# A change to a kernel

A Trainium2 kernel in Tile for eight cores. Each change is traced through the code before it is run; then its result is given, and at the end why.

## The inputs

From the reference program:

~~~python
D_MODEL = 1024
BATCH = 1
SEQ = 1024
DEPTH = 1
D_MIX = D_MODEL
ML_HEADS = 4
ML_DH = 96
ML_W = ML_HEADS * ML_DH
ML_CHUNK = 64
ML_CONV = 4
SB_HEADS = 6
SB_DH = 64
SB_W = SB_HEADS * SB_DH
SB_BLOCK = 128
S5_GROUP_CH = 16
S5_W = D_MIX - ML_W - SB_W
S5_GROUPS = S5_W // S5_GROUP_CH
S5_STATE = 64
S5_DT_MIN = 1e-3
S5_DT_MAX = 1e-1
D_FF = 2816
FFN_CONV = 3
EPS = 1e-6
IN_WIDTHS = (2 * ML_W, ML_W, ML_W, 2 * ML_HEADS, SB_W, SB_W, SB_W, S5_W)
N_IN = 4 * ML_W + 2 * ML_HEADS + 3 * SB_W + S5_W
kernel_name = 'hymba_style_mlstm_stickbreak_s5_hybrid'
_first_inputs = setup_float32
_narrow_inputs = setup_float32
~~~

The reference program's inputs, by name, type and shape, before any split over the cores:

~~~text
x: bfloat16 [1, 1024, 1024]
norm_mix_g: bfloat16 [1, 1024]
w_in: bfloat16 [1, 1024, 2952]
ml_conv_w: bfloat16 [1, 4, 768]
ml_conv_b: bfloat16 [1, 768]
ml_gate_b: bfloat16 [1, 8]
ml_out_g: bfloat16 [1, 4, 96]
sb_q_g: bfloat16 [1, 64]
sb_k_g: bfloat16 [1, 64]
sb_out_g: bfloat16 [1, 6, 64]
s5_a_re: bfloat16 [1, 16, 64]
s5_a_im: bfloat16 [1, 16, 64]
s5_log_dt: bfloat16 [1, 16]
s5_b_re: bfloat16 [1, 16, 64, 16]
s5_b_im: bfloat16 [1, 16, 64, 16]
s5_c_re: bfloat16 [1, 16, 16, 64]
s5_c_im: bfloat16 [1, 16, 16, 64]
s5_d: bfloat16 [1, 16, 16]
s5_glu_w: bfloat16 [1, 256, 256]
s5_glu_b: bfloat16 [1, 256]
s5_out_g: bfloat16 [1, 256]
w_out: bfloat16 [1, 1024, 1024]
norm_ffn_g: bfloat16 [1, 1024]
ffn_w_up: bfloat16 [1, 1024, 5632]
ffn_conv_w: bfloat16 [1, 3, 2816]
ffn_w_down: bfloat16 [1, 2816, 1024]
~~~

## The kernel

This version passes the check below. Parts that the changes do not touch are left out, as marked.

~~~python
import math
import concourse.bass as bass
from concourse import mybir
from contextlib import ExitStack
from concourse.masks import make_identity
F32 = mybir.dt.float32
BF = mybir.dt.bfloat16
AF = mybir.ActivationFunctionType
OP = mybir.AluOpType
AX = mybir.AxisListType
CORES = [list(range(8))]
EPS = 1e-6
def input_shard_spec():
    ax = ("core_a", "core_b", "hbm")
    return {k: (None, ax) for k in ("s5_a_re", "s5_a_im", "s5_log_dt", "s5_b_re", "s5_b_im", "s5_c_re", "s5_c_im", "s5_d")}
def kernel(tc, ins, outs):
    nc = tc.nc
    V, A, G, T, S = nc.vector, nc.scalar, nc.gpsimd, nc.tensor, nc.sync
    pid_s = S.partition_id()
    pid_a = A.partition_id()
    pid_a = A.partition_id()
    pid_v = V.partition_id()
    with (
        nc.allow_low_precision("bf16 operands"),
        nc.allow_non_contiguous_dma("weight slices"),
        tc.sbuf_pool(name="c", bufs=1) as C,
        tc.sbuf_pool(name="w", bufs=1) as W,
        tc.psum_pool(name="ps", bufs=1) as PS,
        ExitStack() as stL,
        ExitStack() as ES,
        ExitStack() as stE,
    ):
        E = stE.enter_context(tc.sbuf_pool(name="e", bufs=1))
        L = stL.enter_context(tc.sbuf_pool(name="l", bufs=1, side="right"))
        def big(shape, dt=F32):
            return PS.tile(shape, dt, tag="big", bufs=2, name="big")
        def sm(shape, dt=F32):
            return PS.tile(shape, dt, tag="sm", bufs=4, name="sm")
        x = ins["x"]
        w_in = ins["w_in"][0]
        stG = E.tile([8, 128], BF, name="stG")
        stA = E.tile([32, 128], BF, name="stA")
        stB = W.tile([128, 128], BF, name="stB")
        V.memset(stA[:], 0.0)
        V.memset(stB[:], 0.0)
        xts = [E.tile([128, 2, 1024], BF, name=f"xt{i}") for i in range(4)]
        wc = E.tile([128, 8, 296], BF, name="wc")
        wh = E.tile([128, 8, 224], BF, name="wh")
        ldt = C.tile([1, 2], BF, name="ldt")
        bnat = E.tile([128, 2, 16], BF, name="bnat")
        cnat = E.tile([32, 2, 64], BF, name="cnat")
        gqk = L.tile([128, 2, 64], BF, name="gqk")
        gb = L.tile([128, 8], BF, name="gb")
        glw = W.tile([128, 2, 256], BF, name="glw")
        glb = W.tile([1, 256], BF, name="glb")
        hm_s = pid_s // 2
        hm_a = pid_a // 2
        hs_s = pid_s % 6
        def wcol(off, n):
            return w_in[:, bass.ds(off, n) if not isinstance(off, int) else slice(off, off + n)].rearrange("(k p) n -> p k n", p=128)
        def rows(ap):
            return ap.rearrange("(r c) -> r c", c=128)
        def xsrc(i):
            return x[0, i * 256:(i + 1) * 256, :].rearrange("(t p) n -> p t n", p=128)
        wt_src = [(wc[:, :, 8 + i * 64:72 + i * 64], wcol(hs_s * 64 + (1544 + 384 * i), 64)) for i in range(3)]
        wt_src += [(wc[:, :, 200 + i * 48:248 + i * 48], wcol(pid_s * 48 + (768 + 384 * i), 48)) for i in range(2)]
        wt_src += [(wc[:, :, 0:8], wcol(1536, 8))]
        wh_src = [(wh[:, :, i * 96:96 + i * 96], wcol(hm_s * 96 + 384 * i, 96)) for i in range(2)]
        wh_src += [(wh[:, :, 192:224], wcol(pid_s * 32 + 2696, 32))]
        cwv = ins["ml_conv_w"][0].rearrange("k (a c) -> k a c", a=2)[:, :, bass.ds(hm_s * 96, 96)]
        cbv = ins["ml_conv_b"][:, :].rearrange("k (a c) -> k a c", a=2)[:, :, bass.ds(hm_s * 96, 96)]
        stC = E.tile([5, 2, 96], BF, name="stC")
        small = [(stA[1:2, :], ins["s5_a_re"][:, :, :].rearrange("a g p -> a (g p)")),
                 (stA[2:3, :], ins["s5_a_im"][:, :, :].rearrange("a g p -> a (g p)")),
                 (ldt[:], ins["s5_log_dt"][:, :]),
                 (stA[3:4, 0:32], ins["s5_d"][:, :, :].rearrange("a g p -> a (g p)")),
                 (stC[0:4], cwv), (stC[4:5], cbv)]
        for i, (bn, cn) in enumerate((("s5_b_re", "s5_c_re"), ("s5_b_im", "s5_c_im"))):
            small.append((bnat[:, i, :], ins[bn][0].rearrange("g p h -> (g p) h")))
            small.append((cnat[:, i, :], ins[cn][0].rearrange("g h p -> (g h) p")))
        late = [(gqk[:, 0, :], ins["sb_q_g"][0].partition_broadcast(128)),
                (gqk[:, 1, :], ins["sb_k_g"][0].partition_broadcast(128)),
                (gb[:], ins["ml_gate_b"][0].partition_broadcast(128)),
                (stB[0:8, :], rows(ins["norm_ffn_g"][0, :])),
                (stB[8:11, :], rows(ins["ml_out_g"][0].rearrange("h d -> (h d)"))),
                (stB[11:14, :], rows(ins["sb_out_g"][0].rearrange("h d -> (h d)"))),
                (stB[14:16, :], rows(ins["s5_out_g"][0])),
                (stB[16:82, :], ins["ffn_conv_w"][0].rearrange("k (f c) -> (k f) c", c=128)),
                (glw[:], ins["s5_glu_w"][0].rearrange("(k p) n -> p k n", p=128)),
                (glb[:], ins["s5_glu_b"][:, :])]
        sx = [tc.alloc_semaphore(f"sx{i}") for i in range(4)]
        sg, swt, swh, ssm, slt = [tc.alloc_semaphore(n) for n in ("sg", "swt", "swh", "ssm", "slt")]
        done = {(sx[i], 16): [xts[i]] for i in range(4)}
        done[(sg, 16)] = [stG]
        done[(swt, 16 * 6)] = [wc]
        done[(swh, 16 * 3)] = [wh]
        done[(ssm, 16 * len(small))] = [stA, stC, ldt, bnat, cnat]
        done[(slt, 16 * len(late))] = [gqk, gb, stB, glw, glb]
        with tc.tile_critical(done=done, name="loads"):
            A.dma_start(out=xts[0][:], in_=xsrc(0)).then_inc(sx[0], 16)
            A.dma_start(out=stG[:], in_=rows(ins["norm_mix_g"][0, :])).then_inc(sg, 16)
            for o, src in wt_src:
                S.dma_start(out=o, in_=src).then_inc(swt, 16)
            S.dma_start(out=xts[1][:], in_=xsrc(1)).then_inc(sx[1], 16)
            for o, src in small:
                S.dma_start(out=o, in_=src).then_inc(ssm, 16)
            for o, src in wh_src:
                S.dma_start(out=o, in_=src).then_inc(swh, 16)
            for i in (2, 3):
                S.dma_start(out=xts[i][:], in_=xsrc(i)).then_inc(sx[i], 16)
            for o, src in late:
                S.dma_start(out=o, in_=src).then_inc(slt, 16)
        idb = C.tile([128, 128], BF, name="idb")
        make_identity(nc, idb[:])
        idf = C.tile([128, 128], F32, name="idf")
        V.tensor_copy(idf[:], idb[:])
        nidf = C.tile([128, 128], F32, name="nidf")
        V.tensor_scalar(out=nidf[:], in0=idb[:], scalar1=-1.0, scalar2=None, op0=OP.mult)
        ones = C.tile([128, 128], F32, name="ones")
        V.memset(ones[:], 1.0)
        onesb = C.tile([1, 128], BF, name="onesb")
        V.memset(onesb[:], 1.0)
        nones = C.tile([128, 128], BF, name="nones")
        V.memset(nones[:], -1.0)
        mhalf = C.tile([128, 16], F32, name="mhalf")
        V.memset(mhalf[:], -0.5)
        kvi = E.tile([128, 145], mybir.dt.int32, name="kvi")
        G.iota(kvi[:, 0:9], pattern=[[1, 9]], base=0, channel_multiplier=0)
        G.iota(kvi[:, 9:17], pattern=[[-1, 8]], base=7, channel_multiplier=0)
        G.iota(kvi[:, 17:145], pattern=[[1, 128]], base=0, channel_multiplier=0)
        kv = E.tile([128, 145], F32, name="kv")
        V.tensor_copy(kv[:], kvi[:])
        gm = E.tile([128, 2], F32, name="gm")
        V.memset(gm[:], 0.0)
        V.memset(gm[0:64, 0:1], 1.0)
        V.memset(gm[64:128, 1:2], 1.0)
        tri = C.tile([128, 128], F32, name="tri")
        G.memset(tri[:], 1.0)
        G.affine_select(out=tri[:], in_=tri[:], compare_op=OP.is_ge, fill=0.0, base=0, pattern=[[1, 128]], channel_multiplier=-1)
        ntri = C.tile([128, 128], BF, name="ntri")
        G.memset(ntri[:], -1.0)
        G.affine_select(out=ntri[:], in_=ntri[:], compare_op=OP.is_gt, fill=0.0, base=0, pattern=[[-1, 128]], channel_multiplier=1)
        ninc = C.tile([128, 128], BF, name="ninc")
        G.memset(ninc[:], -1.0)
        G.affine_select(out=ninc[:], in_=ninc[:], compare_op=OP.is_ge, fill=0.0, base=0, pattern=[[1, 128]], channel_multiplier=-1)
        smask = C.tile([128, 128], BF, name="smask")
        G.memset(smask[:], 0.0)
        G.affine_select(out=smask[:], in_=smask[:], compare_op=OP.is_gt, fill=-30000.0, base=0, pattern=[[1, 128]], channel_multiplier=-1)
        cmask = C.tile([128, 128], BF, name="cmask")
        G.memset(cmask[:], 0.0)
        G.affine_select(out=cmask[:], in_=cmask[:], compare_op=OP.is_ge, fill=-30000.0, base=0, pattern=[[1, 128]], channel_multiplier=-1)
        def rstd(out, ss, n, scale, eps=EPS):
            tmp = C.tile([128, 16], F32, tag="rstdt", name="rstdt", bufs=4)
            G.tensor_scalar(out=tmp[:, :n], in0=ss, scalar1=scale, scalar2=eps, op0=OP.mult, op1=OP.add)
            G.tensor_tensor(out=out, in0=tmp[:, :n], in1=mhalf[:, :n], op=OP.pow)
        def params_g():
            pg = sm([128, 8], BF)
            T.transpose(pg[:], stG[:], idb[0:8, 0:8])
            V.tensor_copy(prmg[:], pg[:])
        def wscale(w):
            for k in range(8):
                V.tensor_scalar(out=w[:, k, :], in0=w[:, k, :], scalar1=prmg[:, k:k + 1], scalar2=None, op0=OP.mult)
        prmg = C.tile([128, 8], F32, name="prmg")
        prmc = C.tile([96, 2, 8], F32, name="prmc")
        prm = C.tile([128, 32], F32, name="prm")
        sp_ = E.tile([128, 24], F32, name="sp_")
        c_ = lambda i: sp_[:, i:i + 1]
        lre, ardt, ft, f8 = c_(0), c_(1), c_(2), c_(3)
        aim = prm[:, 2:3]
        mag = L.tile([128, 17], F32, name="mag")
        trg = L.tile([128, 2, 145], F32, name="trg")
        snt, cst = trg[:, 0, 17:145], trg[:, 1, 17:145]
        dt_ = E.tile([128, 1], F32, name="dt_")
        def params_s5():
            V.tensor_copy(stA[0:1, :].rearrange("p (g c) -> p g c", g=2), ldt[:].unsqueeze(2).to_broadcast([1, 2, 64]))
            pp = sm([128, 32], BF)
            T.transpose(pp[:], stA[:], idb[0:32, 0:32])
            V.tensor_copy(prm[:], pp[:])
            pc = sm([96, 2, 8], BF)
            for i in range(2):
                T.transpose(pc[:, i, 0:5], stC[:, i, :], idb[0:5, 0:5])
            V.tensor_copy(prmc[:, :, 0:5], pc[:, :, 0:5])
            A.activation(dt_[:], prm[:, 0:1], AF.Exp)
        def params_s5b():
            V.tensor_scalar(out=lre, in0=prm[:, 1:2], scalar1=-1e-4, scalar2=None, op0=OP.min)
            V.tensor_tensor(out=ardt, in0=lre, in1=dt_[:], op=OP.mult)
            V.tensor_scalar(out=ft, in0=aim, scalar1=dt_[:, 0:1], scalar2=1.0 / (2 * math.pi), op0=OP.mult, op1=OP.mult)
            MAGIC = 12582912.0
            V.tensor_scalar(out=f8, in0=ft, scalar1=8.0, scalar2=None, op0=OP.mult)
            V.tensor_scalar(out=c_(4), in0=f8, scalar1=MAGIC, scalar2=MAGIC, op0=OP.add, op1=OP.subtract)
            V.tensor_tensor(out=f8, in0=f8, in1=c_(4), op=OP.subtract)
            ang = E.tile([128, 2, 145], F32, name="ang")
            V.tensor_scalar(out=ang[:, 0, 0:17], in0=kv[:, 0:17], scalar1=ft, scalar2=None, op0=OP.mult)
            V.tensor_scalar(out=ang[:, 0, 17:145], in0=kv[:, 17:145], scalar1=f8, scalar2=None, op0=OP.mult)
            V.tensor_scalar(out=ang[:, 1, :], in0=ang[:, 0, :], scalar1=0.25, scalar2=None, op0=OP.add)
            rnd = L.tile([128, 2, 145], F32, tag="sp1", name="rnd")
# ... lines 197 to 200 left out
        xT = E.tile([128, 8, 1024], BF, name="xT")
        ssx = E.tile([128, 8], F32, name="ssx")
        rx_ = E.tile([128, 8], F32, name="rx_")
        pe = L.tile([128, 8, 136], F32, tag="pe", name="pe")
        vt = L.tile([128, 8, 160], BF, name="vt")
        vv = L.tile([128, 8, 49], BF, name="vv")
        V.memset(vv[:, :, 48:49], 1.0)
        sv = vt[:, :, 0:64]
        qraw = E.tile([96, 1027], BF, name="qraw")
        kraw = E.tile([96, 1027], BF, name="kraw")
        V.memset(qraw[:, 0:3], 0.0)
        V.memset(kraw[:, 0:3], 0.0)
        ut = E.tile([32, 1024], BF, name="ut")
        dg = E.tile([96, 2, 4, 96], BF, name="dg")
        qT = L.tile([96, 1024], BF, name="qT")
        kT = L.tile([96, 1024], BF, name="kT")
        qss = L.tile([128, 16], F32, name="qss")
        qrs = L.tile([128, 16], F32, name="qrs")
        hl = L.tile([128, 2, 8, 2, 64], BF, tag="hl", name="hl")
        sqT = L.tile([128, 1024], BF, tag="sqT", name="sqT")
        skT = L.tile([128, 1024], BF, tag="skT", name="skT")
        gqb = L.tile([128, 64], F32, name="gqb")
        def ssq(t):
            jk = L.tile([128, 1024], BF, tag="sp0", name="jk")
            A.activation(jk[:], xts[t // 2][:, t % 2, :], AF.Square, accum_out=ssx[:, t:t + 1])
            rstd(rx_[:, t:t + 1], ssx[:, t:t + 1], 1, 1.0 / 1024)
        def trp(t):
            tp = sm([128, 8, 128], BF)
            for k in range(8):
                T.transpose(tp[:, k, :], xts[t // 2][:, t % 2, k * 128:(k + 1) * 128], idb[:])
            V.tensor_copy(xT[:, :, t * 128:(t + 1) * 128], tp[:])
        def tokproj(t):
            pt = sm([128, 296])
            for k in range(8):
                T.matmul(pt[:], lhsT=xT[:, k, t * 128:(t + 1) * 128], rhs=wc[:, k, 0:296], start=(k == 0), stop=(k == 7))
            V.tensor_scalar(out=pe[:, t, :], in0=pt[:, 0:136], scalar1=rx_[:, t:t + 1], scalar2=None, op0=OP.mult)
            A.activation(vt[:, t, 0:160], pt[:, 136:296], AF.Copy, scale=rx_[:, t:t + 1])
        rbcs = [None, None]
        pjs = [None, None]
        def rbm(h):
            rb = sm([128, 512])
            for t in range(4):
                T.matmul(rb[:, t * 128:(t + 1) * 128], lhsT=rx_[:, h * 4 + t:h * 4 + t + 1].to_broadcast([128, 128]), rhs=idf[:], start=True, stop=True)
            rbcs[h] = L.tile([128, 512], F32, tag="sp2", name="rbc")
            A.copy(rbcs[h][:], rb[:])
        def chA(h):
            hs = slice(h * 512, (h + 1) * 512)
            pj = pjs[h] = big([128, 2, 512])
            for k in range(8):
                T.matmul(pj[:, 0, :], lhsT=wh[:, k, 96:224], rhs=xT[:, k, hs], start=(k == 0), stop=(k == 7))
            for k in range(8):
                T.matmul(pj[0:96, 1, :], lhsT=wh[:, k, 0:96], rhs=xT[:, k, hs], start=(k == 0), stop=(k == 7))
        def chE(h):
            pj, rbc = pjs[h], rbcs[h]
            hs = slice(h * 512, (h + 1) * 512)
            V.tensor_tensor(out=ut[:, hs], in0=pj[96:128, 0, :], in1=rbc[96:128, :], op=OP.mult)
            V.tensor_tensor(out=kraw[:, 3 + h * 512:515 + h * 512], in0=pj[0:96, 0, :], in1=rbc[0:96, :], op=OP.mult)
            V.tensor_tensor(out=qraw[:, 3 + h * 512:515 + h * 512], in0=pj[0:96, 1, :], in1=rbc[0:96, :], op=OP.mult)
        def conv(h):
            hs = slice(h * 512, (h + 1) * 512)
            for i, (src, dst) in enumerate(((kraw, kT), (qraw, qT))):
                cp = sm([96, 512])
                for j in range(4):
                    T.matmul(cp[:], lhsT=dg[:, 1 - i, j, :], rhs=src[:, h * 512 + j:h * 512 + j + 512], start=(j == 0), stop=(j == 3))
                A.activation(dst[:, hs], cp[:], AF.Silu, bias=prmc[:, 1 - i, 4:5])
        qkv = pe[:, :, 8:136].rearrange("p t (a d) -> p t a d", a=2)
        qrv = qrs[:].rearrange("p (t a) -> p t a", a=2)
        def sbn(h):
            ts = slice(h * 4, h * 4 + 4)
            qsq = L.tile([128, 4, 128], F32, tag="sp1", name="qsq")
            A.activation(qsq[:], pe[:, ts, 8:136], AF.Square)
            V.tensor_reduce(out=qss[:, h * 8:h * 8 + 8], in_=qsq[:].rearrange("p t (a d) -> p (t a) d", a=2), axis=AX.X, op=OP.add)
            rstd(qrs[:, h * 8:h * 8 + 8], qss[:, h * 8:h * 8 + 8], 8, 1.0 / 64)
        def sbe1(h):
            ts = slice(h * 4, h * 4 + 4)
            qf = L.tile([128, 4, 64], F32, tag="sp3", name="qf")
            V.tensor_tensor(out=qf[:], in0=qkv[:, ts, 0, :], in1=qrv[:, ts, 0:1].to_broadcast([128, 4, 64]), op=OP.mult)
            G.tensor_tensor(out=hl[:, 1, ts, 0, :], in0=qkv[:, ts, 1, :], in1=qrv[:, ts, 1:2].to_broadcast([128, 4, 64]), op=OP.mult)
            G.tensor_copy(hl[:, 1, ts, 1, :], hl[:, 1, ts, 0, :])
            V.tensor_tensor(out=qf[:], in0=qf[:], in1=gqb[:].unsqueeze(1).to_broadcast([128, 4, 64]), op=OP.mult)
            V.tensor_copy(hl[:, 0, ts, 0, :], qf[:])
            V.tensor_tensor(out=hl[:, 0, ts, 1, :], in0=qf[:], in1=hl[:, 0, ts, 0, :], op=OP.subtract)
        def sbt(h):
            qtp = sm([128, 2, 4, 128], BF)
            for a in (1, 0):
                for t in range(4):
                    T.transpose(qtp[:, a, t, :], hl[:, a, h * 4 + t].rearrange("p a d -> p (a d)"), idb[:])
            hs = slice(h * 512, (h + 1) * 512)
            A.copy(skT[:, hs], qtp[:, 1].rearrange("p a b -> p (a b)"))
            V.tensor_copy(sqT[:, hs], qtp[:, 0].rearrange("p a b -> p (a b)"))
        eps1 = C.tile([128, 2], F32, name="eps1")
        V.memset(eps1[:, 0:1], EPS)
        V.memset(eps1[:, 1:2], 4 * EPS)
        def rstd2(out, ss, n, scale, e=0):
            tmp = C.tile([128, 16], F32, tag="rstdt", name="rstdt", bufs=4)
            A.activation(tmp[:, :n], ss, AF.Sqrt, scale=scale, bias=eps1[:, e:e + 1])
            V.reciprocal(out, tmp[:, :n])
        pw = E.tile([128, 2, 17], F32, name="pw")
        pim, pre = pw[:, 0, :], pw[:, 1, :]
        bb = E.tile([128, 2, 32], F32, name="bb")
        bpad = E.tile([128, 2, 7, 32], BF, name="bpad")
        V.memset(bpad[:], 0.0)
        cb = E.tile([128, 2, 32], F32, name="cb")
        cbn = E.tile([128, 2, 32], F32, name="cbn")
        ee = E.tile([128, 2, 8, 32], BF, name="ee")
        cl = L.tile([128, 2, 16, 32], BF, name="cl")
        V.memset(cl[:, :, 0:7, :], 0.0)
        et = L.tile([128, 2, 2, 128], BF, name="et")
        mt = L.tile([128, 2, 256], BF, name="mt")
        dgd = L.tile([32, 32], BF, name="dgd")
        U = L.tile([128, 2, 128], BF, name="U")
        uv = ut[:].rearrange("p (n t) -> p t n", t=8)
        def s5a():
# ... lines 314 to 330 left out
            bm = E.tile([128, 2, 2, 16], F32, name="bm")
# ... lines 332 to 334 left out
            tb = E.tile([128, 2, 32], F32, name="tb")
# ... lines 336 to 339 left out
        def s5c():
            cst2 = E.tile([32, 2, 2, 64], BF, name="cst2")
            V.tensor_copy(cst2[:], cnat[:].unsqueeze(2).to_broadcast([32, 2, 2, 64]))
            cps = sm([128, 2, 32], BF)
            for i in range(2):
                T.transpose(cps[:, i, :], cst2[:, i].rearrange("p a b -> p (a b)"), idb[0:32, 0:32])
            V.tensor_tensor(out=cb[:].rearrange("p i (g h) -> p i g h", g=2), in0=cps[:].rearrange("p i (g h) -> p i g h", g=2),
                            in1=gm[:].unsqueeze(1).unsqueeze(3).to_broadcast([128, 2, 2, 16]), op=OP.mult)
            V.tensor_scalar(out=cbn[:], in0=cb[:], scalar1=-1.0, scalar2=None, op0=OP.mult)
        def cmul(out_re, out_im, off, n, z, zi_):
            tm = [E.tile([128, 9, 32], F32, tag="cm", bufs=3, name="cm") for _ in range(4)]
            pr = pre[:, off:off + n].unsqueeze(2).to_broadcast([128, n, 32])
            pi = pim[:, off:off + n].unsqueeze(2).to_broadcast([128, n, 32])
            zb = lambda q, i: q[:, i, :].unsqueeze(1).to_broadcast([128, n, 32])
            a, b, c, d = [t[:, :n, :] for t in tm]
            G.tensor_tensor(out=a, in0=pr, in1=zb(z, 0), op=OP.mult)
            G.tensor_tensor(out=b, in0=pi, in1=zb(z, 1), op=OP.mult)
            G.tensor_tensor(out=out_re, in0=a, in1=b, op=OP.subtract)
            G.tensor_tensor(out=c, in0=pr, in1=zb(zi_, 1), op=OP.mult)
            G.tensor_tensor(out=d, in0=pi, in1=zb(zi_, 0), op=OP.mult)
            G.tensor_tensor(out=out_im, in0=c, in1=d, op=OP.add)
        def s5e():
            etp = sm([128, 2, 2, 128], BF)
            for i in range(2):
                for h in range(2):
                    T.transpose(etp[:, i, h, :], ee[:, i, h * 4:h * 4 + 4, :].rearrange("p a b -> p (a b)"), idb[:])
            V.tensor_copy(et[:], etp[:])
        def s5m():
            for h in range(2):
                mp = sm([128, 256])
                n = 0
                for m in range(4):
                    tp = h * 4 + m
                    for i in range(2):
                        T.matmul(mp[:], lhsT=bpad[:, i, 3 - m:7 - m, :].rearrange("p a b -> p (a b)"),
                                 rhs=cl[:, i, 7 - tp:15 - tp, :].rearrange("p a b -> p (a b)"), start=(n == 0), stop=(n == 7))
                        n += 1
                A.copy(mt[:, h, :], mp[:])
        def ucopy():
            for t in range(8):
                o = U[32 * (t % 4):32 * (t % 4) + 32, t // 4, :]
                (V.tensor_copy if t % 2 else A.copy)(o, uv[:, t, :])
        utL = L.tile([32, 1024], BF, tag="utL", name="utL")
        og = L.tile([128, 8, 48], BF, name="og")
        hm_v = pid_v // 2
        gi = L.tile([128, 8], F32, name="gi")
        gf = L.tile([128, 8], F32, name="gf")
        gbs = L.tile([128, 2], F32, name="gbs")
        prmB = C.tile([128, 82], F32, name="prmB")
        nlf = L.tile([128, 8], F32, name="nlf")
        nle = L.tile([128, 9], F32, name="nle")
        nb = L.tile([128, 8], F32, name="nb")
        at = L.tile([128, 8], F32, name="at")
        loc = L.tile([8, 128], F32, name="loc")
        car = L.tile([1, 9], F32, name="car")
        crb = L.tile([128, 9], F32, name="crb")
        Mt = L.tile([128, 8], F32, name="Mt")
        ex = L.tile([128, 4, 8], F32, name="ex")
        V.memset(nle[:, 0:1], 0.0)
        V.memset(car[:, 0:1], 0.0)
        def gate0():
            V.tensor_copy(gi[:].unsqueeze(2), pe[:, :, bass.ds(hm_v, 1)])
            V.tensor_copy(gf[:].unsqueeze(2), pe[:, :, bass.ds(hm_v + 4, 1)])
            V.tensor_copy(gbs[:, 0:1], gb[:, bass.ds(hm_v, 1)])
            V.tensor_scalar(out=gbs[:, 1:2], in0=gb[:, bass.ds(hm_v + 4, 1)], scalar1=-1.0, scalar2=None, op0=OP.mult)
            A.activation(nlf[:], gf[:], AF.Softplus, scale=-1.0, bias=gbs[:, 1:2])
            V.tensor_tensor_scan(out=nle[:, 1:9], data0=ones[:, 0:8], data1=nlf[:], initial=0.0, op0=OP.mult, op1=OP.add)
        def gate1():
            nbp = sm([128, 8])
            T.matmul(nbp[:], lhsT=tri[:], rhs=nlf[:], start=True, stop=False)
            T.matmul(nbp[:], lhsT=ones[:], rhs=nle[:, 0:8], start=False, stop=True)
            V.tensor_copy(nb[:], nbp[:])
            V.scalar_tensor_tensor(out=at[:], in0=gi[:], scalar=gbs[:, 0:1], in1=nb[:], op0=OP.add, op1=OP.add)
        def gate2():
            atp = sm([8, 128])
            T.transpose(atp[:], at[:], idf[:])
            V.tensor_tensor_scan(out=loc[:], data0=ones[0:8, :], data1=atp[:], initial=0.0, op0=OP.mult, op1=OP.max)
        def gate3():
            lst = sm([1, 8])
            T.transpose(lst[:], loc[:, 127:128], idf[0:8, 0:8])
            V.tensor_tensor_scan(out=car[:, 1:9], data0=ones[0:1, 0:8], data1=lst[:], initial=0.0, op0=OP.mult, op1=OP.max)
        def gate4():
            crp = sm([128, 2, 16])
            T.matmul(crp[:, 0, 0:9], lhsT=ones[0:1, :], rhs=car[:], start=True, stop=True)
            T.transpose(crp[:, 1, 0:8], loc[:], idf[0:8, 0:8])
            V.tensor_copy(crb[:], crp[:, 0, 0:9])
            V.tensor_tensor(out=Mt[:], in0=crp[:, 1, 0:8], in1=crb[:, 0:8], op=OP.max)
            V.tensor_tensor(out=ex[:, 0], in0=at[:], in1=crb[:, 1:9], op=OP.subtract)
            V.tensor_tensor(out=ex[:, 1], in0=crb[:, 0:8], in1=Mt[:], op=OP.subtract)
            V.tensor_tensor(out=ex[:, 2], in0=nb[:], in1=Mt[:], op=OP.subtract)
            V.tensor_tensor(out=ex[:, 3], in0=crb[:, 0:8], in1=crb[:, 1:9], op=OP.subtract)
        wz = C.tile([128, 128], BF, name="wz")
        V.memset(wz[:], 0.0)
        def warm(n):
            wp = sm([128, 4, 128])
            for i in range(n):
                T.matmul(wp[:], lhsT=wz[:, 0:128], rhs=wz[:].unsqueeze(1).to_broadcast([128, 4, 128]), start=True, stop=True)
        MS = ES.enter_context(tc.manual_schedule(engines={mybir.EngineType.PE, mybir.EngineType.Activation, mybir.EngineType.DVE, mybir.EngineType.Pool, mybir.EngineType.SP}))
        xown = W.tile([128, 1024], BF, name="xown")
        S.dma_start(out=xown[:], in_=x[0, bass.ds(pid_s * 128, 128), :])
        wo = []
        for n in range(2):
            won = W.tile([128, 8, 512], BF, tag=f"wo{n}", name=f"wo{n}")
            S.dma_start(out=won[:], in_=ins["w_out"][0, :, n * 512:(n + 1) * 512].rearrange("(k p) n -> p k n", p=128))
            wo.append(won)
        wug = W.tile([128, 8, 2816], BF, name="wug")
        wup = ins["ffn_w_up"][0].rearrange("(k p) n -> p k n", p=128)
        for c in range(4):
            S.dma_start(out=wug[:, :, c * 704:(c + 1) * 704], in_=wup[:, :, c * 704:(c + 1) * 704])
        warm(8)
        trp(0)
        trp(1)
# ... lines 452 to 476 left out
        V.tensor_scalar(out=gqb[:], in0=gqk[:, 0, :], scalar1=0.125, scalar2=None, op0=OP.mult)
        V.tensor_tensor(out=gqb[:], in0=gqb[:], in1=gqk[:, 1, :], op=OP.mult)
# ... lines 479 to 504 left out
        gate3()
        warm(6)
        G.tensor_copy(utL[:], ut[:])
        G.tensor_copy(vv[:, :, 0:48], vt[:, :, 64:112])
        V.tensor_scalar(out=dgd[:], in0=idb[0:32, 0:32], scalar1=prm[0:32, 3:4], scalar2=None, op0=OP.mult)
# ... lines 510 to 515 left out
        D = stE.enter_context(tc.sbuf_pool(name="d", bufs=1, reuse_waits="tile"))
        wuv = D.tile([128, 8, 2816], BF, name="wuv")
# ... lines 518 to 520 left out
        def sbz(j):
            n0 = 1024 - 128 * j
            zp = big([128, 1024]) if j < 4 else sm([128, 512])
            for c in range(0, n0, 512):
                e = min(c + 512, n0)
                T.matmul(zp[:, c:e], lhsT=skT[:, j * 128:(j + 1) * 128], rhs=sqT[:, j * 128 + c:j * 128 + e], start=True, stop=(c > 0))
            T.matmul(zp[:, 0:128], lhsT=idb[:], rhs=smask[:], start=False, stop=True)
            sp = L.tile([128, n0], F32, tag=f"sp{j}", name=f"sp{j}")
            A.activation(sp[:], zp[:, :n0], AF.Softplus)
            ls = L.tile([128, n0], BF, tag=f"ls{j}", name=f"ls{j}")
            sps[j], lss[j] = sp, ls
            return zp
        def sbl(j, zp):
            V.tensor_tensor(out=lss[j][:], in0=zp[:, :1024 - 128 * j], in1=sps[j][:], op=OP.subtract)
        def s5bu():
            bu = sm([128, 2, 128])
            for i in range(2):
                for h in range(2):
                    T.matmul(bu[:, i, :], lhsT=et[:, i, h, :], rhs=U[:, h, :], start=(h == 0), stop=(h == 1))
            V.tensor_tensor(out=sr[:, 0:2, :], in0=bu[:], in1=cst.unsqueeze(1).to_broadcast([128, 2, 128]), op=OP.mult)
            V.tensor_tensor(out=sr[:, 2:4, :], in0=bu[:], in1=snt.unsqueeze(1).to_broadcast([128, 2, 128]), op=OP.mult)
            V.tensor_tensor(out=sr[:, 4, :], in0=sr[:, 0, :], in1=sr[:, 3, :], op=OP.add)
            V.tensor_tensor(out=sr[:, 5, :], in0=sr[:, 1, :], in1=sr[:, 2, :], op=OP.subtract)
        def s5scan():
            for i in range(2):
                V.tensor_tensor_scan(out=ws[:, i, :], data0=r8, data1=sr[:, 4 + i, :], initial=0.0, op0=OP.mult, op1=OP.add)
            V.tensor_tensor(out=sr[:, 0:2, :], in0=ws[:], in1=cst.unsqueeze(1).to_broadcast([128, 2, 128]), op=OP.mult)
            V.tensor_tensor(out=sr[:, 2:4, :], in0=ws[:], in1=snt.unsqueeze(1).to_broadcast([128, 2, 128]), op=OP.mult)
            V.tensor_tensor(out=st[:, 0, 1:128], in0=sr[:, 0, 0:127], in1=sr[:, 3, 0:127], op=OP.subtract)
            V.tensor_tensor(out=st[:, 1, 1:128], in0=sr[:, 1, 0:127], in1=sr[:, 2, 0:127], op=OP.add)
        sr = L.tile([128, 6, 128], F32, tag="sr", name="sr")
        ws = L.tile([128, 2, 128], F32, name="ws")
        st = L.tile([128, 2, 128], BF, name="st")
# ... lines 554 to 557 left out
        def ypart(h):
            yp[h] = sm([32, 4, 128])
            for t in range(4 * h, 4 * h + 4):
                ops = [(mt[:, 0, t * 32:t * 32 + 32], U[:, 0, :])]
                if t >= 4:
                    ops.append((mt[:, 1, t * 32:t * 32 + 32], U[:, 1, :]))
                ops += [(dgd[:], uvL[:, t, :])]
                ops += [(cl[:, i, 8 + t, :], st[:, i, :]) for i in range(2)]
                for n, (l, r_) in enumerate(ops):
                    T.matmul(yp[h][:, t % 4, :], lhsT=l, rhs=r_, start=(n == 0), stop=(n == len(ops) - 1))
        def acc(j):
            n0 = 1024 - 128 * j
            G.tensor_tensor(out=sps[j][:, 128:n0], in0=sps[j][:, 128:n0], in1=sps[j + 1][:], op=OP.add)
        z7 = sbz(7)
        z6 = sbz(6)
        s5bu()
        z5 = sbz(5)
        sbl(7, z7)
        sbl(6, z6)
        acc(6)
        z4 = sbz(4)
        sbl(5, z5)
        acc(5)
        z3 = sbz(3)
        z2 = sbz(2)
        sbl(4, z4)
        acc(4)
        dmp = [None, None]
        def dmat(h):
            dmp[h] = sm([128, 4, 128])
            for t in range(4 * h, 4 * h + 4):
                o = dmp[h][:, t % 4, :]
                T.matmul(o, lhsT=Mt[:, t:t + 1].to_broadcast([128, 128]), rhs=nidf[:], start=True, stop=False)
                T.matmul(o, lhsT=idf[:], rhs=at[:, t:t + 1].to_broadcast([128, 128]), start=False, stop=False)
                T.matmul(o, lhsT=idb[:], rhs=cmask[:], start=False, stop=True)
        dmat(0)
        sbl(3, z3)
        acc(3)
        z1 = sbz(1)
        sbl(2, z2)
        acc(2)
        z0 = sbz(0)
        s5scan()
        ypart(0)
        ypart(1)
        dmat(1)
        sbl(1, z1)
        acc(1)
        ktp = sm([128, 8, 96], BF)
        for t in range(8):
            T.transpose(ktp[:, t, :], kT[:, t * 128:(t + 1) * 128], idb[0:96, 0:96])
        kTok = L.tile([128, 8, 96], BF, name="kTok")
        sbl(0, z0)
        V.tensor_copy(kTok[:], ktp[:])
        yg = L.tile([32, 1024], BF, tag="utL", name="yg")
        for h in range(2):
            A.activation(yg[:].rearrange("p (n t) -> p t n", t=8)[:, 4 * h:4 * h + 4, :], yp[h][:], AF.Gelu_apprx_tanh)
        A.activation(ex[:], ex[:], AF.Exp)
        ddpj = L.tile([128, 2, 8, 128], BF, tag="hl", name="ddpj")
        dd, pj = ddpj[:, 0], ddpj[:, 1]
        for i in range(2):
            A.activation(dd[:, 4 * i:4 * i + 4], dmp[i][:], AF.Exp)
        ytp = sm([128, 8, 32], BF)
        for t in range(8):
            T.transpose(ytp[:, t, :], yg[:, t * 128:(t + 1) * 128], idb[0:32, 0:32])
        send5 = C.tile([128, 8, 32], BF, name="send5")
        V.tensor_copy(send5[:], ytp[:])
        rx5 = C.tile([128, 8, 32], BF, name="rx5")
        rxm = C.tile([128, 8, 50], BF, name="rxm")
        rxs = C.tile([128, 8, 64], BF, name="rxs")
        def a2a(dst, src):
            with tc.collective(replica_groups=CORES, shared_outs=[dst[:]], sems=1) as cc:
                (recv,) = cc.sems
                cc.remote_dma_broadcast_einops(dst[:], src[:], remote_sem=recv, rearrange="R p S f -> S p R f")
                cc.wait_inc(recv, 16, acquire=[dst[:]])
        a2a(rx5, send5)
        ajs = [None] * 8
        def ep_(j):
            n0 = 1024 - 128 * j
            ep = big([128, 1024])
            for c in range(0, n0, 512):
                e = min(c + 512, n0)
                T.matmul(ep[:, c:e], lhsT=idb[:], rhs=lss[j][:, c:e], start=True, stop=False)
                lo = max(128, c)
                T.matmul(ep[:, c:e], lhsT=ntri[:], rhs=sps[j][:, c:e].bitcast(BF)[:, 1::2], start=False, stop=(lo >= e))
                if lo < e:
                    T.matmul(ep[:, lo:e], lhsT=(nones if j == 0 else ninc)[:], rhs=sps[j + 1][:, lo - 128:e - 128].bitcast(BF)[:, 1::2], start=False, stop=True)
            aj = L.tile([128, n0], BF, tag=f"ls{j}", name=f"aj{j}")
            A.activation(aj[:], ep[:, :n0], AF.Exp)
            ajs[j] = aj
        scp = big([128, 8, 128])
        for t in range(8):
            T.matmul(scp[:, t, :], lhsT=kT[:, t * 128:(t + 1) * 128], rhs=qT[:, t * 128:(t + 1) * 128], start=True, stop=True)
        ve = L.tile([128, 8, 49], BF, name="ve")
        V.tensor_tensor(out=ve[:], in0=vv[:], in1=ex[:, 0].unsqueeze(2).to_broadcast([128, 8, 49]), op=OP.mult)
        dC = sm([96, 8, 49])
        for t in range(7):
            T.matmul(dC[:, t, :], lhsT=kTok[:, t, :], rhs=ve[:, t, :], start=True, stop=True)
        V.tensor_tensor(out=pj, in0=scp[:], in1=dd, op=OP.mult)
        ep_(0)
        Cs = L.tile([96, 7, 49], F32, tag="sqT", name="Cs")
        V.tensor_copy(Cs[:, 0, :], dC[:, 0, :])
        for t in range(1, 7):
            V.scalar_tensor_tensor(out=Cs[:, t, :], in0=Cs[:, t - 1, :], scalar=ex[0:96, 3, t:t + 1], in1=dC[:, t, :], op0=OP.mult, op1=OP.add)
        Cb = L.tile([96, 7, 49], BF, name="Cb")
        V.tensor_copy(Cb[:], Cs[:])
        hpA = sm([128, 8, 64])
        for t in range(8):
            T.matmul(hpA[:, t, 0:49], lhsT=pj[:, t, :], rhs=vv[:, t, :], start=True, stop=True)
        ep_(1)
        hpB = sm([128, 8, 64])
        for t in range(1, 8):
            T.matmul(hpB[:, t, 0:49], lhsT=qT[:, t * 128:(t + 1) * 128], rhs=Cb[:, t - 1, :], start=True, stop=True)
        SC = 96.0 ** -0.5
        dn = L.tile([128, 8], F32, name="dn")
        hn = L.tile([128, 8, 49], F32, tag="skT", name="hn")
        V.memset(hn[:, 0, :], 0.0)
        V.tensor_tensor(out=hn[:, 1:8, :], in0=hpB[:, 1:8, 0:49], in1=ex[:, 1, 1:8].unsqueeze(2).to_broadcast([128, 7, 49]), op=OP.mult)
        V.tensor_tensor(out=hn[:], in0=hn[:], in1=hpA[:, :, 0:49], op=OP.add)
        ep_(2)
        V.scalar_tensor_tensor(out=dn[:].unsqueeze(2), in0=hn[:, :, 48:49], scalar=-1.0, in1=hn[:, :, 48:49], op0=OP.mult, op1=OP.max)
        V.scalar_tensor_tensor(out=dn[:], in0=dn[:], scalar=SC, in1=ex[:, 2], op0=OP.mult, op1=OP.max)
        V.reciprocal(dn[:], dn[:])
        hhq = L.tile([128, 2, 8, 48], F32, tag="sr", name="hhq")
        hh, hq = hhq[:, 0], hhq[:, 1]
        V.scalar_tensor_tensor(out=hh, in0=hn[:, :, 0:48], scalar=SC, in1=dn[:].unsqueeze(2).to_broadcast([128, 8, 48]), op0=OP.mult, op1=OP.mult)
        V.tensor_tensor(out=hq, in0=hh, in1=hh, op=OP.mult)
        hss = L.tile([128, 8], F32, name="hss")
        sendm = C.tile([128, 8, 50], BF, name="sendm")
        V.scalar_tensor_tensor(out=sendm[:, :, 0:48], in0=og[:], scalar=1.0, in1=hh, op0=OP.add, op1=OP.mult)
        V.tensor_reduce(out=hss[:], in_=hq, axis=AX.X, op=OP.add)
        V.tensor_copy(sendm[:, :, 48:49], hss[:].unsqueeze(2))
        V.tensor_tensor(out=sendm[:, :, 49:50], in0=hss[:].unsqueeze(2), in1=sendm[:, :, 48:49], op=OP.subtract)
        a2a(rxm, sendm)
        y5 = rx5[:].rearrange("p r d -> p (r d)")
        def glu1():
            yt = sm([128, 2, 128], BF)
            for k in range(2):
                T.transpose(yt[:, k, :], y5[:, k * 128:(k + 1) * 128], idb[:])
            V.tensor_copy(yT[:], yt[:])
        def glu2():
            gp = sm([128, 256])
            T.matmul(gp[:], lhsT=onesb[:], rhs=glb[:], start=True, stop=False)
            for k in range(2):
                T.matmul(gp[:], lhsT=yT[:, k, :], rhs=glw[:, k, :], start=False, stop=(k == 1))
            A.activation(th[:], gp[:], AF.Tanh, scale=0.5)
            V.scalar_tensor_tensor(out=h5[:], in0=th[:], scalar=1.0, in1=y5, op0=OP.add, op1=OP.mult)
        def glu3():
            A.activation(j5[:], h5[:], AF.Square, accum_out=s5s[:])
            rstd(r5[:], s5s[:], 1, 0.25 / 256)
            V.tensor_scalar(out=mix[:, 384:640], in0=h5[:], scalar1=r5[:, 0:1], scalar2=0.5, op0=OP.mult, op1=OP.mult)
        yT = C.tile([128, 2, 128], BF, name="yT")
        th = C.tile([128, 256], F32, name="th")
        h5 = C.tile([128, 256], F32, name="h5")
        j5 = C.tile([128, 256], BF, name="j5")
        s5s = C.tile([128, 1], F32, name="s5s")
        r5 = C.tile([128, 1], F32, name="r5")
        mix = C.tile([128, 640], BF, name="mix")
        ep_(3)
        ops_ = [None, None]
        def av(t):
            if t % 4 == 0:
                ops_[t // 4] = sm([128, 4, 64])
            for j in range(t + 1):
                T.matmul(ops_[t // 4][:, t % 4, :], lhsT=ajs[j][:, (t - j) * 128:(t - j + 1) * 128], rhs=sv[:, j, :], start=(j == 0), stop=(j == t))
        oss = L.tile([128, 8], F32, name="oss")
        ors = L.tile([128, 8], F32, name="ors")
        oq = L.tile([128, 8, 64], F32, tag="pe", name="oq")
        sends = C.tile([128, 8, 64], BF, name="sends")
        def onorm(a, b):
            A.activation(oq[:, a:b], ops_[a // 4][:], AF.Square)
        def osend(a, b):
            V.tensor_tensor(out=sends[:, a:b], in0=ops_[a // 4][:], in1=ors[:, a:b].unsqueeze(2).to_broadcast([128, b - a, 64]), op=OP.mult)
        ep_(4)
        glu1()
        av(0)
        av(1)
        ep_(5)
        glu2()
        av(2)
        ep_(6)
        av(3)
        ep_(7)
        ppb = sm([128, 128], BF)
        T.transpose(ppb[:], stB[:], idb[:])
        V.tensor_copy(prmB[:], ppb[:, 0:82])
        glu3()
        onorm(0, 4)
        av(4)
        av(5)
        av(6)
        av(7)
        onorm(4, 8)
        A.activation(s5s[:], s5s[:], AF.Sqrt)
        V.tensor_reduce(out=oss[:], in_=oq[:], axis=AX.X, op=OP.add)
        rstd2(ors[:], oss[:], 8, 1.0 / 64)
        osend(0, 4)
        osend(4, 8)
        a2a(rxs, sends)
        warm(24)
        mss = C.tile([128, 4], F32, name="mss")
        V.tensor_reduce(out=mss[:], in_=rxm[:, :, 48:50].rearrange("p (h a) c -> p h a c", a=2), axis=AX.XY, op=OP.add)
        mrs = C.tile([128, 4], F32, name="mrs")
        rstd2(mrs[:], mss[:], 4, 4.0 / 96, 1)
        for a in range(2):
            V.tensor_tensor(out=mix[:, 0:384].rearrange("p (h a d) -> p h a d", h=4, a=2)[:, :, a, :], in0=rxm[:, a::2, 0:48],
                            in1=mrs[:].unsqueeze(2).to_broadcast([128, 4, 48]), op=OP.mult)
        mxa = sm([128, 5, 128], BF)
        for i, c in enumerate((0, 128, 256, 384, 512)):
            T.transpose(mxa[:, i, :], mix[:, c:c + 128], idb[:])
        mxTa = C.tile([128, 5, 128], BF, name="mxTa")
        V.tensor_tensor(out=mxTa[:, 0:3], in0=mxa[:, 0:3], in1=prmB[:, 8:11].unsqueeze(2).to_broadcast([128, 3, 128]), op=OP.mult)
        V.tensor_tensor(out=mxTa[:, 3:5], in0=mxa[:, 3:5], in1=prmB[:, 14:16].unsqueeze(2).to_broadcast([128, 2, 128]), op=OP.mult)
        xp = big([128, 1024])
        def opa(n):
            for i, k in enumerate((0, 1, 2, 6, 7)):
                T.matmul(xp[:, n * 512:(n + 1) * 512], lhsT=mxTa[:, i, :], rhs=wo[n][:, k, :], start=(i == 0), stop=False)
        opa(0)
        mxb = sm([128, 3, 128], BF)
        for i in range(3):
            T.transpose(mxb[:, i, :], rxs[:, 2 * i:2 * i + 2, :].rearrange("p a d -> p (a d)"), idb[:])
        mxTb = C.tile([128, 3, 128], BF, name="mxTb")
        V.tensor_tensor(out=mxTb[:], in0=mxb[:], in1=prmB[:, 11:14].unsqueeze(2).to_broadcast([128, 3, 128]), op=OP.mult)
        opa(1)
        for n in range(2):
            for i in range(3):
                T.matmul(xp[:, n * 512:(n + 1) * 512], lhsT=mxTb[:, i, :], rhs=wo[n][:, 3 + i, :], start=False, stop=(i == 2))
        stL.close()
        L = stL.enter_context(tc.sbuf_pool(name="l2", bufs=1, side="right", reuse_waits="tile"))
        wd = L.tile([128, 22, 1024], BF, name="wd")
        V.memset(wd[0:1, 0, 0:1], 0.0)
        wdn = ins["ffn_w_down"][0].rearrange("(f p) n -> p f n", p=128)
        for n in range(2):
            for c in range(0, 22, 11):
                S.dma_start(out=wd[:, c:c + 11, n * 512:(n + 1) * 512], in_=wdn[:, c:c + 11, n * 512:(n + 1) * 512])
        x2b = L.tile([128, 1024], BF, name="x2b")
        jk2 = L.tile([128, 1024], BF, name="jk2")
        s2 = C.tile([128, 2], F32, name="s2")
        h2T = L.tile([128, 8, 128], BF, name="h2T")
        for n in range(2):
            cs_ = slice(n * 512, (n + 1) * 512)
            V.tensor_tensor(out=x2b[:, cs_], in0=xp[:, cs_], in1=xown[:, cs_], op=OP.add)
        for n in range(2):
            cs_ = slice(n * 512, (n + 1) * 512)
            A.activation(jk2[:, cs_], x2b[:, cs_], AF.Square, accum_out=s2[:, n:n + 1])
            h2p = sm([128, 4, 128], BF)
            for k in range(4):
                T.transpose(h2p[:, k, :], x2b[:, n * 512 + k * 128:n * 512 + (k + 1) * 128], idb[:])
            V.tensor_tensor(out=h2T[:, n * 4:n * 4 + 4], in0=h2p[:], in1=prmB[:, n * 4:n * 4 + 4].unsqueeze(2).to_broadcast([128, 4, 128]), op=OP.mult)
        x2 = L.tile([128, 1024], F32, name="x2")
        V.tensor_tensor(out=s2[:, 0:1], in0=s2[:, 0:1], in1=s2[:, 1:2], op=OP.add)
        r2 = C.tile([128, 1], F32, name="r2")
        rstd2(r2[:], s2[:, 0:1], 1, 1.0 / 1024)
        V.tensor_tensor(out=x2[:], in0=xp[:], in1=xown[:], op=OP.add)
        rbs = D.tile([128, 128], F32, name="rbs")
        gbuf = D.tile([128, 22, 130], BF, name="gbuf")
        groups = [(f, min(f + 4, 22)) for f in range(0, 22, 4)]
        def up(w, f0, f1):
            ps = sm([128, 4, 128])
            for f in range(f0, f1):
                for k in range(8):
                    T.matmul(ps[:, f - f0, :], lhsT=w[:, k, f * 128:(f + 1) * 128], rhs=h2T[:, k, :], start=(k == 0), stop=(k == 7))
            return ps
        cw = lambda k, f: prmB[:, 16 + k * 22 + f:17 + k * 22 + f]
        ca = D.tile([128, 22, 128], BF, name="ca")
        def cvg(f0, f1):
            t0 = L.tile([128, 4, 126], F32, tag="cv", name="cv", bufs=2)
            for f in range(f0, f1):
                A.activation(t0[:, f - f0, :], gbuf[:, f, 4:130], AF.Copy, scale=cw(2, f))
            fp = [f for f in range(f0, f1) if f % 3 == 2]
            fv = [f for f in range(f0, f1) if f % 3 != 2]
            for f in fp:
                t1 = L.tile([128, 2, 126], F32, tag="cp", name="cp", bufs=2)
                for k in range(2):
                    A.activation(t1[:, k, :], gbuf[:, f, 2 + k:128 + k], AF.Copy, scale=cw(k, f))
                G.tensor_tensor(out=t0[:, f - f0, :], in0=t0[:, f - f0, :], in1=t1[:, 1, :], op=OP.add)
                G.tensor_tensor(out=ca[:, f, 2:128], in0=t0[:, f - f0, :], in1=t1[:, 0, :], op=OP.add)
            for f in fv:
                V.scalar_tensor_tensor(out=t0[:, f - f0, :], in0=gbuf[:, f, 3:129], scalar=cw(1, f), in1=t0[:, f - f0, :], op0=OP.mult, op1=OP.add)
            for f in fv:
                V.scalar_tensor_tensor(out=ca[:, f, 2:128], in0=gbuf[:, f, 2:128], scalar=cw(0, f), in1=t0[:, f - f0, :], op0=OP.mult, op1=OP.add)
        prev = None
        for f0, f1 in groups:
            ps = up(wug, f0, f1)
            if f0 == 0:
                rb2 = sm([128, 128])
                T.matmul(rb2[:], lhsT=r2[:].to_broadcast([128, 128]), rhs=idf[:], start=True, stop=True)
                A.copy(rbs[:], rb2[:])
            V.tensor_tensor(out=gbuf[:, f0:f1, 2:130], in0=ps[:, 0:f1 - f0, :], in1=rbs[:].unsqueeze(1).to_broadcast([128, f1 - f0, 128]), op=OP.mult)
            if prev:
                cvg(*prev)
            prev = (f0, f1)
        cvg(*prev)
        hal = C.tile([128, 22, 2], BF, name="hal")
        G.tensor_copy(hal[:], gbuf[:, :, 128:130])
        halo = C.tile([128, 9, 44], BF, name="halo")
        G.memset(halo[:, 0, :], 0.0)
        with tc.collective(replica_groups=CORES, shared_outs=[halo[:, 1:9, :]], sems=1) as cc:
            (recv,) = cc.sems
            cc.remote_dma_broadcast_einops(halo[:, 1:9, :], hal[:].rearrange("p f t -> p (f t)"), remote_sem=recv, repeat="R p c -> S p R c")
            cc.wait_inc(recv, 16, acquire=[halo[:, 1:9, :]])
        wb = lambda k: prmB[:, 16 + k * 22:38 + k * 22].unsqueeze(2).to_broadcast([128, 22, 2])
        c0 = D.tile([128, 3, 22, 2], F32, name="c0")
        vb2 = D.tile([128, 22, 2], F32, name="vb2")
        def silu(i):
            f0, f1 = groups[i]
            A.activation(ca[:, f0:f1, 2:128], ca[:, f0:f1, 2:128], AF.Silu)
        for gi_, (f0, f1) in enumerate(groups):
            ps = up(wuv, f0, f1)
            if gi_ == 0:
                silu(0)
            if gi_ < 5:
                silu(gi_ + 1)
            V.tensor_tensor(out=ca[:, f0:f1, 2:128], in0=ca[:, f0:f1, 2:128], in1=ps[:, 0:f1 - f0, 2:128], op=OP.mult)
            A.copy(vb2[:, f0:f1, :], ps[:, 0:f1 - f0, 0:2])
            if gi_ == 3:
                V.tensor_copy(gbuf[:, :, 0:2], halo[:, bass.ds(pid_v, 1), :].rearrange("p o (f t) -> p (o f) t", t=2))
                for k in range(3):
                    V.tensor_tensor(out=c0[:, k], in0=gbuf[:, :, k:k + 2], in1=wb(k), op=OP.mult)
                V.tensor_tensor(out=c0[:, 0], in0=c0[:, 0], in1=c0[:, 1], op=OP.add)
                V.tensor_tensor(out=c0[:, 0], in0=c0[:, 0], in1=c0[:, 2], op=OP.add)
                A.activation(c0[:, 1], c0[:, 0], AF.Silu)
        V.tensor_tensor(out=ca[:, :, 0:2], in0=c0[:, 1], in1=vb2[:], op=OP.mult)
        dp = big([128, 1024])
        yo = L.tile([128, 1024], BF, name="yo")
        ev0 = W.tile([128, 8, 512], BF, tag="wo0", name="ev0")
        ev1 = W.tile([128, 2, 8, 256], BF, tag="wo1", name="ev1")
        for c0_, c1_, ev in ((0, 512, ev0[:]), (512, 768, ev1[:, 0]), (768, 1024, ev1[:, 1])):
            cs_ = slice(c0_, c1_)
            for f in range(22):
                T.matmul(dp[:, cs_], lhsT=ca[:, f, :], rhs=wd[:, f, cs_], start=(f == 0), stop=(f == 21))
            V.scalar_tensor_tensor(out=yo[:, cs_], in0=dp[:, cs_], scalar=r2[:, 0:1], in1=x2[:, cs_], op0=OP.mult, op1=OP.add)
            with tc.collective(replica_groups=CORES, shared_outs=[ev], sems=1) as cc:
                (recv,) = cc.sems
                cc.remote_dma_broadcast_einops(ev, yo[:, cs_], remote_sem=recv, repeat="R p f -> S p R f")
                cc.wait_inc(recv, 16, acquire=[ev])
            S.dma_start(out=outs[0][0][:, cs_].rearrange("(r p) f -> p r f", p=128), in_=ev)
~~~

## The check

Each version is built for the chip and then run in the instruction-level simulator with its race detector on. The run must end, and the outputs must be finite and agree with the reference within bounds. A version can fail by a data race, a semaphore race, a deadlock, NaN or inf, wrong values, a read of memory that it has not written, or a refusal by the build. The simulator fills memory that was never written with NaN and refuses most reads of bytes that still belong to an earlier tile. Tile gives a tile its slot at its first write; tiles of one tag take their slots in the order in which the code first writes them, while other ready work may be reordered; a deadlock over slots is found when the kernel is built.

## Change 1, to the kernel above

~~~diff
--- before.py
+++ after.py
@@ -2,6 +2,7 @@
 import concourse.bass as bass
 from concourse import mybir
 from contextlib import ExitStack
+from concourse.libnrt import TRN2_NUM_CORES_PER_NODE, PhysicalAddress, get_dma_mask_from_physical, logical_to_physical_core_id
 from concourse.masks import make_identity
 F32 = mybir.dt.float32
 BF = mybir.dt.bfloat16
@@ -754,7 +755,7 @@
         osend(0, 4)
         osend(4, 8)
         a2a(rxs, sends)
-        warm(24)
+        warm(16)
         mss = C.tile([128, 4], F32, name="mss")
         V.tensor_reduce(out=mss[:], in_=rxm[:, :, 48:50].rearrange("p (h a) c -> p h a c", a=2), axis=AX.XY, op=OP.add)
         mrs = C.tile([128, 4], F32, name="mrs")
@@ -879,16 +880,25 @@
                 A.activation(c0[:, 1], c0[:, 0], AF.Silu)
         V.tensor_tensor(out=ca[:, :, 0:2], in0=c0[:, 1], in1=vb2[:], op=OP.mult)
         dp = big([128, 1024])
-        yo = L.tile([128, 1024], BF, name="yo")
+        pieces = ((0, 512), (512, 896), (896, 1024))
+        yos = [L.tile([128, b - a], BF, name=f"yo{a}") for a, b in pieces]
         ev0 = W.tile([128, 8, 512], BF, tag="wo0", name="ev0")
-        ev1 = W.tile([128, 2, 8, 256], BF, tag="wo1", name="ev1")
-        for c0_, c1_, ev in ((0, 512, ev0[:]), (512, 768, ev1[:, 0]), (768, 1024, ev1[:, 1])):
-            cs_ = slice(c0_, c1_)
-            for f in range(22):
-                T.matmul(dp[:, cs_], lhsT=ca[:, f, :], rhs=wd[:, f, cs_], start=(f == 0), stop=(f == 21))
-            V.scalar_tensor_tensor(out=yo[:, cs_], in0=dp[:, cs_], scalar=r2[:, 0:1], in1=x2[:, cs_], op0=OP.mult, op1=OP.add)
-            with tc.collective(replica_groups=CORES, shared_outs=[ev], sems=1) as cc:
-                (recv,) = cc.sems
-                cc.remote_dma_broadcast_einops(ev, yo[:, cs_], remote_sem=recv, repeat="R p f -> S p R f")
-                cc.wait_inc(recv, 16, acquire=[ev])
-            S.dma_start(out=outs[0][0][:, cs_].rearrange("(r p) f -> p r f", p=128), in_=ev)
+        ev1 = W.tile([128, 4096], BF, tag="wo1", name="ev1")
+        evs = [ev0[:], ev1[:, 0:3072].rearrange("p (r f) -> p r f", r=8), ev1[:, 3072:4096].rearrange("p (r f) -> p r f", r=8)]
+        with tc.collective(replica_groups=CORES, shared_outs=[ev0[:], ev1[:]], sems=3) as cc:
+            for (a, b), yo, ev, sem in zip(pieces, yos, evs, cc.sems):
+                for f in range(22):
+                    T.matmul(dp[:, a:b], lhsT=ca[:, f, :], rhs=wd[:, f, a:b], start=(f == 0), stop=(f == 21))
+                V.scalar_tensor_tensor(out=yo[:], in0=dp[:, a:b], scalar=r2[:, 0:1], in1=x2[:, a:b], op0=OP.mult, op1=OP.add)
+                for arm in tc.SwitchCoreId([mybir.EngineType.Pool], n=2 * TRN2_NUM_CORES_PER_NODE):
+                    me = arm.logical % 8
+                    dst = logical_to_physical_core_id(arm.logical - me, arm.node_id_4, trn_type="TRN2")
+                    src = int(arm) % TRN2_NUM_CORES_PER_NODE
+                    engines, mask = [e for e in range(16) if get_dma_mask_from_physical(src, dst) >> e & 1], 0
+                    for e in engines[:8]:
+                        mask |= 1 << e
+                    pa = PhysicalAddress.from_phys(dst)
+                    cc.remote_dma(ev[:, me, :], yo[:], remote_sem=sem, pid=pa.pnc, routing_id=pa.rid, dma_engine_mask=mask)
+                    if me == 0:
+                        cc.wait_inc(sem, 64, acquire=[ev])
+                S.dma_start(out=outs[0][0][:, a:b].rearrange("(r p) f -> p r f", p=128), in_=ev)
~~~

### Trace

1. The hunks, in order.
 - Import: adds four names from `concourse.libnrt`.
 - `warm(24)` becomes `warm(16)`: fewer dummy matmuls into one `sm` slot.
 - `yo` is split into three `L` tiles `yo0`, `yo512`, `yo896`. The pieces are (0,512), (512,896), (896,1024).
 - `ev1` becomes [128, 4096] in tag `wo1`, with views of 3072 and 1024 columns. `ev0` keeps its shape.
 - Three broadcast collectives become one with `sems=3`. Each piece has a `SwitchCoreId` on Pool, a `remote_dma` to one core, and `wait_inc(sem, 64)` only where `me == 0`.
 - The output DMA stays unconditional and moves inside the collective.

2. `warm`. `wp` is written and never read, and `wz` is set once. The count feeds no semaphore or index. The `sm` allocation order is unchanged, since `warm` still takes exactly one tile. Only time changes.

3. Sizes.
 - The `yo` tiles take 1024 + 768 + 256 = 2048 bytes per partition, the same as the old `yo`.
 - `ev1` takes 4096 × 2 = 8192 bytes, equal to `wo1` at 8 × 512 × 2.
 - `ev1[:, 0:3072]` with r=8 gives f=384, and 896 − 512 = 384. `ev1[:, 3072:4096]` gives f=128, and 1024 − 896 = 128. `ev0[:, me, :]` is 512 wide against `yo0` at 512.
 - Every source and destination shape is [128, f] for its piece.

4. PSUM. `dp` is [128, 1024] F32, two banks.
 - Piece 0 fills bank 0. Piece 1 fills columns 0 to 383 of bank 1, and piece 2 fills columns 384 to 511 of the same bank.
 - Could piece 2's `start` damage piece 1? The Trainium skill on PSUM says a first matmul clears the bank's written bits and not its data. Piece 1 closed at f=21 before piece 2's f=0, and PE matmuls complete in program order. Its sum therefore stands.
 - The Vector read of `dp[:, 512:896]` shares a bank with the later PE write. Both go through one `dp` tile, and Tile orders two engines on the same bank of a tensor. No collision follows.

5. Vector operands. `yo[:]` is BF in SBUF, `in0` is the single PSUM input, `x2[:, a:b]` is F32 in SBUF and `r2` is a [128,1] scalar. The changes from the old instruction are the split width and the separate output tiles. `yo` is written in full before each `remote_dma` reads it. Piece 1's write and piece 0's send are on separate tiles.

6. The address arithmetic in an arm.
 - Arm with logical 0: `me` 0, destination logical 0, its own core.
 - Arm with logical 3: `me` 3, destination logical 3 − 3 = 0.
 - Arm with logical 7: `me` 7, destination logical 0. Logical 8 starts the next group with destination 8.
 - The writes land in `ev[:, 0]` to `ev[:, 7]`, eight disjoint slices on one receiver. Row order matches the output `(r p)`, because core r computed tokens r·128 onwards through `xown`. The index is `me`, the core's own position in the group, the same use as `pid_s * 128`.
 - `get_dma_mask_from_physical(src, dst) >> e & 1` parses as shift, then and. `engines[:8]` keeps at most eight.

7. The count 64. The old broadcast waited for 16: eight senders, each spreading 16 engines over eight destinations, makes two per sender, and 8 × 2 = 16. Now each sender gives all of its chosen engines to one destination: 8 senders × 8 engines = 64. This agrees if the mask function offers at least eight engines for each pair, the self pair included. The printed lines do not show that function, so the constant fits but that property is unseen. A shorter list on any core would leave the receiver short of 64.

8. Could the waits cross? Each piece has its own semaphore from `cc.sems`, so piece 1's increments cannot fill piece 0's wait. The DMA page of the Trainium skill warns of exactly that with a shared semaphore; the three names avoid it. On cores 1 to 7 no one increments these semaphores and no one waits on them.

9. Deadlock. Core 0's Pool runs send 0, wait 0, send 1, wait 1, send 2, wait 2. Cores 1 to 7 run send 0, send 1, send 2 with no wait between. Core 0 sends its own slice before each wait, and no peer needs anything from core 0 beyond the collective's entry. The chain ends. A core 1 that runs ahead writes piece 2 into `ev1[:, 3072:4096]`, bytes that core 0 reads only after wait 2.

10. Are the receive buffers free when the first remote write arrives? `ev0` and `ev1` replace `wo0` and `wo1`, last read in `opa` and in the `mxTb` matmuls. Both are listed in `shared_outs`, so readiness covers both slots before any send. The old code announced `ev` per piece; the new announcement is earlier but includes all of the bytes. Later pieces do not reuse a region, so one announcement suffices.

11. Who writes `ev` on cores 1 to 7 before `S.dma_start(... in_=ev)`? No sender targets them, so nobody does. The DMA still runs there.
 - The bytes were filled earlier by the `wo` loads, so they are finite weight data and not NaN.
 - The collective declares `ev0` and `ev1` as its outputs, which gives the tiles an owner in the traced program. A check by physical writer on those cores could refuse the read instead.
 - Their `outs` then hold copies of `w_out` data. Whether that fails depends on whether the comparison takes each core's copy or the group leader's. `outs` is a per-core copy: if it were one shared tensor, eight cores already wrote all of it in the passing version with nothing ordering them.

12. The read on core 0. `acquire=[ev]` in the `me == 0` arm precedes the SP DMA, and the Switch is scheduled as one unit ahead of it. The SP queue therefore waits for the Pool unit, which ends after 64 increments. Piece 0 on core 0 is complete when stored, and pieces 1 and 2 likewise.

13. Weighing. Arithmetic, shapes, banks, counts and waits close on the leader core. The riskiest new access is the unconditional output DMA on cores 1 to 7, which reads `ev` with no remote write behind it. It holds finite bytes under a declared collective output, and the leader's copy is closed by `cc.wait_inc(sem, 64, acquire=[ev])`. If all eight copies are compared the result is wrong values; if the simulator tracks the writer, a refused read comes first. The consistent leader-only design, with 64 matching its sends, tips the forecast narrowly towards a pass.

Verdict before the run: it passes the check (chance of passing: 59 in 100).

### Result

The version read memory that it had not written, or went out of bounds.

~~~text
concourse.bass_interp.WorkerFailure: Worker process crashed during simulation: 3 (exit code 1), 4 (exit code 1), 5 (exit code 1)
Worker 3 raised RuntimeError: Attempt to read data for sbuf tensor ev0_1823 (id: 224) accessed memory that's potentially conflicting with
- wo0_294 (line 443, id: 92)
(The other workers' errors are in this exception's `raised`, and on stderr.)
~~~

## Trying a fix

Step 11 found this: worker 3's output DMA reads `ev0_1823` (id 224), whose bytes still belong to `wo0_294` (id 92, line 443). Pieces in `ev1` share the fault. The store moves into the `me == 0` arm, so that it exists only where data arrives.

~~~diff
--- before.py
+++ after.py
@@ -891,5 +891,5 @@
                     T.matmul(dp[:, a:b], lhsT=ca[:, f, :], rhs=wd[:, f, a:b], start=(f == 0), stop=(f == 21))
                 V.scalar_tensor_tensor(out=yo[:], in0=dp[:, a:b], scalar=r2[:, 0:1], in1=x2[:, a:b], op0=OP.mult, op1=OP.add)
-                for arm in tc.SwitchCoreId([mybir.EngineType.Pool], n=2 * TRN2_NUM_CORES_PER_NODE):
+                for arm in tc.SwitchCoreId([mybir.EngineType.Pool, mybir.EngineType.SP], n=2 * TRN2_NUM_CORES_PER_NODE):
                     me = arm.logical % 8
                     dst = logical_to_physical_core_id(arm.logical - me, arm.node_id_4, trn_type="TRN2")
@@ -902,3 +902,3 @@
                     if me == 0:
                         cc.wait_inc(sem, 64, acquire=[ev])
-                S.dma_start(out=outs[0][0][:, a:b].rearrange("(r p) f -> p r f", p=128), in_=ev)
+                        S.dma_start(out=outs[0][0][:, a:b].rearrange("(r p) f -> p r f", p=128), in_=ev)
~~~

Only the leader now reads `ev`, and its store waits for that arm's 64 increments, so no core reads bytes left by `wo0` or `wo1`. SP joins the switch because the store runs on it. The main risk is that the check also compares the outputs of cores 1 to 7, which are now unwritten. A mask with fewer than eight engines, or the two-engine switch itself, could show a second fault. A pass is somewhat likelier than not. Chance of passing: 62 in 100.

The patched version passed the check.

The pass confirms that the stores on cores 1 to 7 were the fault, and that the check accepts those cores leaving `outs` unwritten; the patched version was not run on a chip. The patch cures the fault and gives up a written output on cores 1 to 7. SP's place in the switch was not tested alone. Issuing the store from Pool inside the same arm is another possible mend, and it was not tried.

## Why change 1 failed

The check's own text gives the rule: the simulator refuses most reads of bytes that still belong to an earlier tile, and this one was refused although the bytes were finite. Before the change, `repeat="R p f -> S p R f"` pushed a slice from every core to every core, so each core's `ev` was filled before the same store. On a chip (not run) the failing version would store finite weight data as the output of cores 1 to 7.

The trace in hindsight. Step 11 reached the place: "No sender targets them, so nobody does. The DMA still runs there." It then took the listing in `shared_outs` to give the tile an owner on cores that receive nothing, and finite old bytes to suffice. Step 13 named the refused read and set it aside because the design looked consistent.

Step 9's "send 0, wait 0" and step 12's wait for "the Pool unit" are wrong: `cc.wait_inc` by default executes nothing and holds no engine; the later store, which reads the acquired `ev`, waits for the count. Step 8's claim that on cores 1 to 7 no one increments these semaphores and no one waits on them is wrong too: the failing version's store after the join waits for the largest count over the arms, 64, and the join pads the other arms up to it. In the patched version the store is inside the arm and waits for that arm's count.

Step 11's other worry, that wrong outputs on cores 1 to 7 might fail the comparison, was not borne out for absent ones: the patched version writes no output there and passed.

To carry over. When a broadcast to all cores becomes a send to one, list every read of the receive tile that still runs on the other cores. If that tile is a new one in a reused slot and nothing has written it on such a core, the simulator refuses most of those reads, however finite the old bytes are.
